# A change to a kernel

A Trainium2 kernel in raw Bass. Each change is traced through the code before it is run; then its result is given, and at the end why.

## The inputs

From the reference program:

~~~python
D_MODEL = 1024
BATCH = 1
SEQ = 512
DEPTH = 1
DEC_BATCH = 1
DEC_SEQ = 64
PAST_LEN = 128
CHUNK = 64
D_MIX = D_MODEL
POOL_WIDTH = D_MIX // 2
POOL_WINDOWS = (2, 4, 8, 16)
POOL_GROUPS = len(POOL_WINDOWS)
POOL_GROUP = POOL_WIDTH // POOL_GROUPS
POOL_HIST = max(POOL_WINDOWS) - 1
GLA_HEADS = 4
GLA_DV = (D_MIX - POOL_WIDTH) // GLA_HEADS
GLA_DK = GLA_DV // 2
GATE_RANK = 16
GATE_NORMALIZER = 16.0
N_IN = POOL_WIDTH + 2 * GLA_HEADS * GLA_DK + 2 * GLA_HEADS * GLA_DV + GATE_RANK
SPLITS = (POOL_WIDTH,
          POOL_WIDTH + GLA_HEADS * GLA_DK,
          POOL_WIDTH + 2 * GLA_HEADS * GLA_DK,
          POOL_WIDTH + 2 * GLA_HEADS * GLA_DK + GLA_HEADS * GLA_DV,
          POOL_WIDTH + 2 * GLA_HEADS * GLA_DK + 2 * GLA_HEADS * GLA_DV)
NUM_EXPERTS = 32
TOP_K = 4
EXPERT_FF = D_MODEL
SWIGLU_LIMIT = 7.0
SWIGLU_ALPHA = 1.702
MOE_BLOCK = 128
LN_EPS = 1e-5
RMS_EPS = 1e-6
kernel_name = "hybrid_pool_gla_moe_stream_step"
_drawn_inputs = setup_inputs
def setup_inputs(seed: int = 0) -> dict:
    key = jax.random.key(seed)
    ks = jax.random.split(key, 24)
    beta = (8.0 * DEPTH) ** -0.25
    nrm = lambda kk, shape, s: jax.random.normal(kk, shape, jnp.float32) * s
    return {
        "x_prompt": nrm(ks[0], (BATCH, SEQ, D_MODEL), 1.0),
        "x_sample": nrm(ks[1], (DEC_BATCH, DEC_SEQ, D_MODEL), 1.0),
        "state_pool": nrm(ks[2], (DEPTH, DEC_BATCH, POOL_HIST, POOL_WIDTH), 1.0),
        "state_gla": nrm(ks[3], (DEPTH, DEC_BATCH, GLA_HEADS, GLA_DK, GLA_DV), 1.0),
        "w_in": nrm(ks[4], (DEPTH, D_MODEL, N_IN), D_MODEL ** -0.5),
        "w_pool": nrm(ks[5], (DEPTH, POOL_GROUPS, POOL_GROUP, POOL_GROUP), POOL_GROUP ** -0.5),
        "pool_scale": 1.0 + nrm(ks[6], (DEPTH, POOL_WIDTH), 0.02),
        "w_gate_up": nrm(ks[7], (DEPTH, GATE_RANK, GLA_HEADS * GLA_DK), GATE_RANK ** -0.5),
        "b_gate": nrm(ks[8], (DEPTH, GLA_HEADS * GLA_DK), 0.01),
        "gla_norm_w": 1.0 + nrm(ks[9], (DEPTH, GLA_DV), 0.02),
        "w_out": nrm(ks[10], (DEPTH, D_MIX, D_MODEL), beta * D_MIX ** -0.5),
        "ln1_g": 1.0 + nrm(ks[11], (DEPTH, D_MODEL), 0.02),
        "ln1_b": nrm(ks[12], (DEPTH, D_MODEL), 0.01),
        "w_router": nrm(ks[13], (DEPTH, D_MODEL, NUM_EXPERTS), D_MODEL ** -0.5),
        "b_router": nrm(ks[14], (DEPTH, NUM_EXPERTS), 0.01),
        "w_gu": nrm(ks[15], (DEPTH, NUM_EXPERTS, D_MODEL, 2 * EXPERT_FF), D_MODEL ** -0.5),
        "b_gu": nrm(ks[16], (DEPTH, NUM_EXPERTS, 2 * EXPERT_FF), 0.01),
        "w_down": nrm(ks[17], (DEPTH, NUM_EXPERTS, EXPERT_FF, D_MODEL), beta * EXPERT_FF ** -0.5),
        "b_down": nrm(ks[18], (DEPTH, NUM_EXPERTS, D_MODEL), 0.01),
        "ln2_g": 1.0 + nrm(ks[19], (DEPTH, D_MODEL), 0.02),
        "ln2_b": nrm(ks[20], (DEPTH, D_MODEL), 0.01),
    }
def setup_inputs(seed=0):
    import zlib
    import numpy as np
    out = dict(_drawn_inputs(seed))
    spreads = {}
    factors = {'pool_scale': 2.768,
     'b_gate': 7.911,
     'b_router': 2.938,
     'b_gu': 8.0,
     'b_down': 8.0,
     'ln2_g': 2.834,
     'ln2_b': 5.898}
    for name, (base, spread) in spreads.items():
        noise = np.random.default_rng([zlib.crc32(name.encode()), seed]).standard_normal(out[name].shape)
        drawn = base * np.exp(spread * noise) if base else spread * noise
        out[name] = __import__('jax').numpy.asarray(drawn.astype(out[name].dtype))
    for name, factor in factors.items():
        out[name] = (out[name] * factor).astype(out[name].dtype)
    return out
~~~

## The kernel

This version passes the check below. Parts that the changes do not touch are left out, as marked.

~~~python
import concourse.bass as bass
from concourse import mybir
from contextlib import ExitStack
F32 = mybir.dt.float32
I32 = mybir.dt.int32
U32 = mybir.dt.uint32
F16 = mybir.dt.float16
ALU = mybir.AluOpType
ACT = mybir.ActivationFunctionType
AX = mybir.AxisListType
P = 128
D = 1024
KT = D // P
PROMPT, SAMPLE = 512, 64
TOK = PROMPT + SAMPLE
TILES = 5
ROWS = [P, P, P, P, SAMPLE]
RUN = 5
SHORT = 3
PLACES = PROMPT + SHORT + SAMPLE + 1
HOLD = PLACES // RUN
SPAN = P * RUN
CHUNK = 64
NCH = TOK // CHUNK
# ... lines 25 to 30 left out
E = 32
TOPK = 4
FF = 1024
BLK = 96
MAXB = -(-TOK // BLK)
# ... lines 36 to 42 left out
W_UP, X_UP = 1024.0, 256.0
ROW_BUFS = 4
BUFS = 8
DOWN = 1.0 / (W_UP * X_UP)
CLAMP = 80.0 * GATE_NORM
def build(nc, x_prompt, x_sample, state_pool, state_gla, w_in, w_pool, pool_scale, w_gate_up,
          b_gate, gla_norm_w, w_out, ln1_g, ln1_b, w_router, b_router, w_gu, b_gu, w_down,
          b_down, ln2_g, ln2_b, y_prompt, y_sample, pool_prompt, gla_prompt, pool_sample,
          gla_sample):
    with ExitStack() as ctx:
# ... lines 53 to 59 stand in the diff
                        wide[1][:, 512:1024]]
        h_dram = nc.dram_tensor("h_rows", (SPAN, D), F32, kind="Internal").ap()
        part_dram = nc.dram_tensor("part_rows", (TOPK * SPAN, D), F32, kind="Internal").ap()
        def slot(s, a, b):
            return ring[:, s * SLOT:(s + 1) * SLOT].rearrange("p (a b) -> p a b", a=a)
        cursor = [0]
        def take(n, at=None):
# ... lines 67 to 73 stand in the diff
        tri = take(P)
        iota1 = take(P)
        iota_e = take(E)
        wr_sb = take(KT * E).rearrange("p (k e) -> p k e", e=E)
        br_sb = take(E)
# ... lines 79 to 85 stand in the diff
        n_over = take(2)
        n_over_i = take(2).bitcast(I32)
        small = take(96)
        A = cursor[0]
        xh, xl = [take(KT * TOK // 2).bitcast(F16).rearrange("p (k t) -> p k t", k=KT) for _ in range(2)]
        ext = take(GROUPS * EXTW).rearrange("p (g t) -> p g t", g=GROUPS)
        qk_at = cursor[0]
        qk = take(4 * TOK).rearrange("p (m t) -> p m t", m=4)
        dec_at = cursor[0]
        G = take(2 * TOK).rearrange("p (m t) -> p m t", m=2)
        B = take(2 * TOK).rearrange("p (m t) -> p m t", m=2)
        X = take(2 * TOK).rearrange("p (m t) -> p m t", m=2)
        zeros = work[:, 19887:19887 + 512]
        r = take(TILES * 512).rearrange("p (t e) -> p t e", t=TILES)
        wglr = take(KT * RANK).rearrange("p (k r) -> p k r", k=KT)
        glr_hl = [take(KT * RANK // 2).bitcast(F16).rearrange("p (k r) -> p k r", k=KT) for _ in range(2)]
# ... lines 102 to 109 left out
        xn = ring[:, 6 * SLOT:6 * SLOT + TILES * D].rearrange("p (t d) -> p t d", t=TILES)
        o_nat = ring[:, 6 * SLOT + 5120:6 * SLOT + 7680].rearrange("p (t e) -> p t e", t=TILES)
        tail7 = 6 * SLOT + 5120
        glrT = ring[0:RANK, tail7:tail7 + TOK]
        wgu16 = ring[0:RANK, tail7 + TOK:tail7 + TOK + 256]
        aux = ring[0:7, tail7 + 1920:tail7 + 1920 + P]
        hist = ring[0:HIST, tail7 + 832:tail7 + 832 + 512]
        keep = ring[:, tail7 + 1344:tail7 + 1344 + TOK]
# ... lines 118 to 129 left out
        bguT = take((E + 1) * 16, A + PLACES).rearrange("p (e f) -> p e f", f=16)
        pick, pick_g = [take(TOPK * E, dec_at + 3456 + i * TOPK * E).rearrange("p (k e) -> p k e", k=TOPK)
                        for i in range(2)]
        hT = [take(KT * P, A + 2304 + i * KT * P).rearrange("p (k t) -> p k t", k=KT)
              for i in range(2)]
        oT = take(4 * TOK, qk_at).rearrange("p (m t) -> p m t", m=4)
        sig = take(TILES * 512, dec_at).rearrange("p (t e) -> p t e", t=TILES)
        lng = take(D, dec_at)
        lnb = take(D, dec_at + D)
        cursor[0] = A + 2304
        g1 = take(4 * BLK).rearrange("p (c s) -> p c s", c=4)
        u1 = take(4 * BLK).rearrange("p (c s) -> p c s", c=4)
        sg = take(4 * BLK).rearrange("p (c s) -> p c s", c=4)
# ... lines 143 to 156 stand in the diff
            return work[:, at:at + n // 2].bitcast(F16)
        end_tok = [small[0:BLK, 92 + i:93 + i] for i in range(2)]
        y31_hi = half_at(A, D)
# ... lines 160 to 174 stand in the diff
        whi, wlo = split_w[:BUFS], split_w[BUFS:]
        orow_at = cursor[0]
        bd = work[BLK:P, orow_at:orow_at + D]
        orow = take(D)[0:BLK, :]
        cur = take(2)
        cur_i = take(2).bitcast(I32)
        before = take(E * (MAXB - 1))
# ... lines 182 to 187 stand in the diff
        yt = run(2 * D)
        part = [run(2 * D + RUN * D * (j + 1)) for j in range(TOPK - 1)]
        assert 2 * D + 2 * RUN * D <= 3 * SLOT and 2 * D + 4 * RUN * D <= 6 * SLOT
        part.append(work[:, dec_at:dec_at + RUN * D].rearrange("p (t d) -> p t d", t=RUN))
        assert dec_at + RUN * D <= orow_at
# ... lines 193 to 201 left out
        dve_order, pool_order, act_order = sem("dve_order"), sem("pool_order"), sem("act_order")
# ... lines 203 to 228 left out
        zeroed, tok_known = sem("zeroed"), sem("tok_known")
# ... lines 230 to 234 left out
        square_done = sem("square_done")
        cnt_done = sem("cnt_done")
# ... lines 237 to 242 stand in the diff
        gate_free, gate_min = sem("gate_free"), sem("gate_min")
        up_free, up_clip, sig_done, gate_up = sem("up_free"), sem("up_clip"), sem("sig_done"), sem("gate_up")
# ... lines 245 to 255 left out
        def parts(p):
            at = PIECES[p][3] * SLOT
            return [ring[:, at + i * SLOT // 2:at + (i + 1) * SLOT // 2].bitcast(F16)
                    .rearrange("p (k n) -> p k n", k=KT) for i in range(2)]
# ... lines 260 to 286 left out
            def step(ins):
                ins.then_inc(s, 1)
                n[0] += 1
                eng.wait_ge(s, n[0])
            return step
        block = ctx.enter_context(nc.Block())
# ... lines 293 to 295 left out
        def packed(s, u):
            at = s * SLOT + (u % 4) * KT * P
            return ring[:, at:at + KT * P].rearrange("p (k n) -> p k n", k=KT)
# ... lines 299 to 307 left out
        def _(sp):
# ... lines 309 to 323 left out
            assert len(loads) == N_SMALL + N_LATER
            for p, (_, c, s, _) in enumerate(PIECES):
# ... lines 326 to 339 left out
            def load(e, i, s):
                src = w_gu[bass.ds(e, 1), i] if i < 4 else w_down[bass.ds(e, 1), i - 4]
# ... lines 342 to 392 left out
        def _(pool):
# ... lines 394 to 477 left out
            def scatter(n, p):
                if isinstance(n, int):
                    pool.wait_ge(dst_known, n + 1)
# ... lines 481 to 489 left out
            for n in range(E):
                if n + 2 < E:
                    gather(n + 2, (n + 2) % ROW_BUFS, n % 2)
                if n == 1:
                    pool.iota(tok_row, pattern=[[1, RUN], [RUN, HOLD]], base=0, channel_multiplier=0,
                              allow_small_or_imprecise_dtypes=True).then_inc(tok_known, 1)
# ... lines 496 to 513 left out
        def _(act):
# ... lines 515 to 534 left out
            def evac(i):
                kind, m, a, n = units[i]
                if kind == "v":
                    act.wait_ge(proj_ready, i + 1)
                    pb = unit_bank(i)
                    first = act.activation(v64[:, 2 * m, :], pb[0:64, :], ACT.Copy, scale=DOWN)
                    if n == P:
                        act.activation(v64[:, 2 * m + 1, :], pb[64:128, :], ACT.Copy, scale=DOWN)\
# ... lines 543 to 547 left out
            def split_hi(j):
# ... lines 549 to 553 left out
                act.activation(parts(p)[0][:, :, b * P:(b + 1) * P], src[:, :, b * P:(b + 1) * P], ACT.Copy,
                               scale=W_UP).then_inc(win_hi, 1)
            for t in range(TILES):
                n = ROWS[t]
                for b in range(2):
                    act.wait_ge(xT_filled, 2 * t + b + 1)
                    act.activation(xh[:, 4 * b:4 * b + 4, t * P:t * P + n], banks[b][:, 0:4 * P]
                                   .rearrange("p (k t) -> p k t", k=4)[:, :, 0:n], ACT.Copy, scale=X_UP)\
# ... lines 562 to 564 left out
            for i in range(END["gk"]):
                if i == 4:
                    act.wait_ge(small_in, 16 * N_SMALL)
                    act.activation(glr_hl[0], wglr, ACT.Copy, scale=W_UP).then_inc(glr_hi, 1)
# ... lines 569 to 578 left out
            act.activation(G, X, ACT.Exp, scale=1.0 / GATE_NORM).then_inc(act_order, 1)
            act.wait_ge(act_order, 2)
            act.activation(X, X, ACT.Exp, scale=-1.0 / GATE_NORM).then_inc(mid_exp, 1)
            evac(END["gk"] + 2)
            act.wait_ge(qd_done, 1)
            act.activation(G, B, ACT.Exp, scale=1.0 / GATE_NORM).then_inc(b_exp, 1)
            act.wait_ge(last_diff, 1)
            act.activation(X, X, ACT.Exp, scale=-1.0 / GATE_NORM).then_inc(last_exp, 1)
            for i in range(END["gk"] + 3, END["v"]):
                evac(i)
            def evac_kbl(f):
# ... lines 590 to 592 left out
                act.activation(kbln[:, c0:c0 + nc_, :], banks[f % 2][0:CHUNK, 0:256 * nc_]
                               .rearrange("p (c n) -> p c n", n=256), ACT.Copy).then_inc(kbl_out, 1)
            def evac_z(i):
                g, (a, n) = i // 2, ((0, 512), (512, 64))[i % 2]
                act.wait_ge(z_ready, i + 1 if i % 2 else i + 2)
                act.activation(ext[:, g, a:a + n], z_bank(i)[:, 0:n], ACT.Copy,
                               scale=auxT[:, 2 + g:3 + g]).then_inc(z_out, 1)
            def evac_o(i):
# ... lines 601 to 603 left out
                act.activation(o_nat[base:base + CHUNK, c // 2, :], banks[4 + i % 2][0:CHUNK, :], ACT.Copy)\
# ... lines 605 to 614 left out
            def evac_oT(t):
                n = ROWS[t]
                act.wait_ge(oT_ready, t + 1)
                act.activation(oT[:, :, t * P:t * P + n], banks[t % 2][:, 0:4 * P]
                               .rearrange("p (m t) -> p m t", m=4)[:, :, 0:n], ACT.Copy,
                               scale=auxT[:, 6:7]).then_inc(oT_out, 1)
            for t in range(TILES):
                evac_oT(t)
            def evac_hT(t):
# ... lines 624 to 626 left out
                for b in range(2):
                    act.wait_ge(hT_ready, 2 * t + b + 1)
                    act.activation(hT[t % 2][:, 4 * b:4 * b + 4, 0:n], banks[b][:, 0:4 * P]
                                   .rearrange("p (m t) -> p m t", m=4)[:, :, 0:n], ACT.Copy).then_inc(hT_out, 1)
# ... lines 631 to 638 left out
                n = ROWS[t]
                act.activation(small[0:n, 16:20], small[0:n, 0:4], ACT.Exp, bias=small[0:n, 8:9],
                               accum_out=small[0:n, 20:21]).then_inc(top_exp, 1)
# ... lines 642 to 649 stand in the diff
                act.wait_ge(unit_used, unit_done(n, u) - BUFS)
                act.activation(whi[u % BUFS], packed(s, u), ACT.Copy, scale=W_UP).then_inc(hi_done, 1)
            def swish(n, half):
                act.wait_ge(gate_min, n * 2 + (half + 1))
                act.wait_ge(hm_done, n * 2 + (half + 2))
                act.activation(sg, g1, ACT.Sigmoid, scale=SWISH).then_inc(sig_done, 1)
            def weigh(n, p):
                act.wait_ge(down_read, down_done(n))
                if not isinstance(n, int):
# ... lines 659 to 661 left out
                act.activation(orow, wide[1 if isinstance(n, int) else 0][0:BLK, :], ACT.Copy, scale=slots[p][:, 5:6])\
# ... lines 663 to 666 left out
            for n in range(E):
# ... lines 668 to 676 left out
                if n == 4:
                    act.wait_ge(bd_in, 16)
                    act.activation(y30_hi[BLK:P, :], bd, ACT.Copy)
                    act.activation(y31_hi[BLK:P, :], bd, ACT.Copy).then_inc(bd_hi, 1)
                if n + 2 < E:
                    weigh(n, n % ROW_BUFS)
                elif n + 1 < E:
                    act.wait_ge(down_read, down_done(n))
                    act.activation(y30_hi[0:BLK, :], wide[1][0:BLK, :], ACT.Copy, scale=slots[n % ROW_BUFS][:, 5:6])\
# ... lines 686 to 688 left out
            act.activation(gatesT[:, 0:PROMPT], bank[0][0:E, :], ACT.Copy).then_inc(gatesT_out, 1)
            act.activation(gatesT[:, PROMPT + SHORT:PROMPT + SHORT + SAMPLE], bank[1][0:E, 0:SAMPLE], ACT.Copy)\
               .then_inc(gatesT_out, 1)
            act.wait_ge(gatesT_out, 2)
            act.activation(hot30[BLK:P, :].rearrange("e (t p) -> e t p", t=RUN),
                           gatesT.rearrange("e (p t) -> e t p", t=RUN), ACT.Copy).then_inc(gates_hi, 1)
            act.wait_ge(down_read, down_done(E - 1))
            act.activation(y31_hi[0:BLK, :], wide[1][0:BLK, :], ACT.Copy, scale=slots[(E - 1) % ROW_BUFS][:, 5:6])\
# ... lines 697 to 708 left out
            for t in range(RUN):
                n = HOLD
                act.wait_ge(sum_ready, t + 1)
                act.activation(part[0][0:n, t, :], yt[0:n, t, :], ACT.Square, scale=D ** -0.5,
                               bias=small[0:n, 40 + t:41 + t], accum_out=small[0:n, 48 + t:49 + t]).then_inc(square_done, 1)
        @block.tensor
        def _(pe):
            def mm(out, w, x, start, stop):
                return pe.matmul(out, w, x, start=start, stop=stop, skip_group_check=True)
            pe.wait_ge(made, 1)
            for t in range(TILES):
                n = ROWS[t]
                pe.wait_ge(x_in[t], 16)
                for b in range(2):
# ... lines 723 to 725 left out
                    for k in range(4):
                        last = pe.transpose(banks[b][:, k * P:k * P + n],
                                            xn[0:n, t, (4 * b + k) * P:(4 * b + k + 1) * P], ident[0:n, 0:n])
                    last.then_inc(xT_filled, 1)
            pe.wait_ge(xT_out, 10)
            def unit_out(i):
# ... lines 732 to 743 left out
                if kind == "gk":
                    pe.wait_ge(proj_out, END["glr"])
                    last = mm(pb[:, 0:n], wgu16[:, m * P:(m + 1) * P], glrT[:, a:a + n], True, True)
                wh, wl = glr_hl if kind == "glr" else parts(KINDS.index(kind)) if kind != "gk" else (None, None)
                xs = slice(a, a + n)
                for k in range(KT if kind != "gk" else 0):
                    if kind in ("v", "r"):
                        mm(pb[0:n, :], xh[:, k, xs], wh[:, k, :], k == 0, False)
                        mm(pb[0:n, :], xh[:, k, xs], wl[:, k, :], False, False)
                        last = mm(pb[0:n, :], xl[:, k, xs], wh[:, k, :], False, k == KT - 1)
# ... lines 754 to 760 left out
            for i in range(END["v"]):
                if i == END["qk"]:
# ... lines 763 to 766 left out
                    pe.transpose(banks[0][:, 32:39], aux, ident[0:7, 0:7]).then_inc(xT_filled, 1)
# ... lines 768 to 796 left out
            def z_product(i):
# ... lines 798 to 805 left out
                mm(z_bank(i)[:, 0:n], wp_sb[:, g, :], ext[:, g, a:a + n], True, True).then_inc(z_ready, 1)
            def chunk(i):
# ... lines 808 to 823 left out
                for h in range(HEADS):
                    o = banks[4 + i % 2][0:CHUNK, h * DV:(h + 1) * DV]
                    mm(o, attT[:, c, h, :], v64[:, c, h * DV:(h + 1) * DV], True, False)
                    last = mm(o, qb[:, h, c * CHUNK:(c + 1) * CHUNK], S[:, h, :], False, True)
# ... lines 828 to 841 left out
            def mix(t, half):
# ... lines 843 to 846 left out
                for k in range(4 * half, 4 * half + 4):
                    w = ext[:, k, t * P:t * P + n] if k < 4 else oT[:, k - 4, t * P:t * P + n]
                    for c in range(2):
                        last = mm(wide[t % 2][0:n, c * 512:(c + 1) * 512], w,
                                  slot(4 + half, 4, 1024)[:, k % 4, c * 512:(c + 1) * 512],
                                  k == 0, k == KT - 1)
# ... lines 853 to 860 left out
            for t in range(TILES):
# ... lines 862 to 865 left out
                for m in range(4):
                    last = pe.transpose(banks[t % 2][:, m * P:m * P + n], o_nat[0:n, t, m * P:(m + 1) * P],
                                        ident[0:n, 0:n])
# ... lines 869 to 872 left out
            def hT_and_logits(t):
                n = ROWS[t]
                pe.wait_ge(h_done, t + 1)
                for b in range(2):
                    pe.wait_ge(hT_out, 2 * t - 1 + b) if t else pe.wait_ge(oT_out, TILES)
                    for k in range(4):
                        last = pe.transpose(banks[b][:, k * P:k * P + n],
                                            xn[0:n, t, (4 * b + k) * P:(4 * b + k + 1) * P], ident[0:n, 0:n])
# ... lines 881 to 884 left out
                for k in range(KT):
                    last = mm(banks[2][0:n, 0:E], hT[t % 2][:, k, 0:n], wr_sb[:, k, :], k == 0, k == KT - 1)
                last.then_inc(logit_ready, 1)
            def positions(t):
# ... lines 889 to 896 left out
                for s in range(t):
                    mm(o, ones[:, 0:n], member[:, s, :], s == 0, False)
                pe.wait_ge(routed, t + 1)
                mm(o, tri[0:n, 0:n], member[0:n, t, :], t == 0, True).then_inc(pos_ready, 1)
# ... lines 901 to 916 left out
            def table(m, e):
                pe.wait_ge(hot_ready, m + 1)
                if not isinstance(m, int) or m > 0:
                    pe.wait_ge(table_copied, m)
                if not isinstance(m, int) or m > 1:
                    pe.wait_ge(gT_out, m * 2 - 2)
                if isinstance(m, int) and m == 1:
# ... lines 924 to 943 stand in the diff
            def unit(n, u, q):
                half, which = u // 8, (u // 4) % 2
# ... lines 946 to 950 left out
                if u == 8 and not isinstance(n, int):
# ... lines 952 to 954 left out
                for k in range(KT):
                    mm(o, whi[u % BUFS][:, k, :], xhi[q][:, k, :], k == 0, False)
                    mm(o, whi[u % BUFS][:, k, :], xlo[q][:, k, :], False, False)
                    last = mm(o, wlo[u % BUFS][:, k, :], xhi[q][:, k, :], False, k == KT - 1)
                last.then_inc(unit_used, 1)
            def down(n, s, got):
                if isinstance(n, int):
# ... lines 962 to 965 left out
                for k in range(KT):
# ... lines 967 to 970 left out
                    for c in range(2):
                        last = mm(wide[1 if isinstance(n, int) else 0][0:BLK, c * 512:(c + 1) * 512], hm[:, k, :],
                                  w[:, k % 4, c * 512:(c + 1) * 512], k == 0, k == KT - 1)
# ... lines 974 to 977 left out
            for n in range(E):
# ... lines 979 to 984 left out
                if n + 1 == E:
                    for t in range(TILES):
                        o = bank[0][0:E, t * P:(t + 1) * P] if t < 4 else bank[1][0:E, 0:SAMPLE]
                        last = pe.transpose(o, gates[0:ROWS[t], t, :], ident[0:ROWS[t], 0:ROWS[t]])
# ... lines 989 to 1008 left out
            def half(t, lhs, rhs, start):
                for c in range(2):
                    mm(wide[t % 2][0:HOLD, c * 512:(c + 1) * 512], lhs[:, t * HOLD:(t + 1) * HOLD],
                       rhs[:, c * 512:(c + 1) * 512], start, False)
            def known(t):
                if t >= 2:
                    pe.wait_ge(sum_sent, t - 1)
                half(t, hot30, y30_hi, True)
                half(t, hot30, y30_lo, False)
                if t == 0:
                    pe.wait_ge(part_in[TOPK - 1], 16)
                for c in range(2):
                    mm(wide[t % 2][0:HOLD, c * 512:(c + 1) * 512], ident[0:HOLD, 0:HOLD],
                       part[TOPK - 1][0:HOLD, t, c * 512:(c + 1) * 512], False, False)
            def last_known(t):
                half(t, hot31, y31_hi, False)
                for c in range(2):
                    last = mm(wide[t % 2][0:HOLD, c * 512:(c + 1) * 512], hot31[0:BLK, t * HOLD:(t + 1) * HOLD],
# ... lines 1027 to 1040 left out
        def _(dve):
            step = in_order(dve, dve_order)
            dve.wait_ge(made, MADE)
            step(dve.reciprocal(rcnt, rcnt))
# ... lines 1045 to 1051 stand in the diff
                    dve.wait_ge(xT_hi, 2 * t + b + 1)
                    dve.scalar_tensor_tensor(xl[:, 4 * b:4 * b + 4, t * P:t * P + n], banks[b][:, 0:4 * P]
                                             .rearrange("p (k t) -> p k t", k=4)[:, :, 0:n], X_UP,
                                             xh[:, 4 * b:4 * b + 4, t * P:t * P + n], ALU.mult, ALU.subtract)\
                       .then_inc(xT_out, 1)
            def split_lo(j):
# ... lines 1058 to 1060 left out
                dve.scalar_tensor_tensor(lo[:, :, c], slot(PIECES[p][2], 8, 512)[:, :, c], W_UP, hi[:, :, c],
# ... lines 1062 to 1065 left out
            dve.scalar_tensor_tensor(glr_hl[1], wglr, W_UP, glr_hl[0], ALU.mult, ALU.subtract).then_inc(glr_lo, 1)
# ... lines 1067 to 1078 left out
            for m in range(2):
                step(dve.tensor_tensor_scan(B[:, m, :], keep, G[:, m, :], 0.0, ALU.mult, ALU.add))
# ... lines 1081 to 1130 left out
            def state(i, c):
# ... lines 1132 to 1135 left out
                for h in range(HEADS):
                    last = dve.scalar_tensor_tensor(S_new[:, h, :], S_old[:, h, :], decay[:, h, c:c + 1],
                                                    banks[i % 2][0:DK, h * DV:(h + 1) * DV], ALU.mult, ALU.add)
                last.then_inc(s_done, 1)
                dve.wait_ge(s_done, i + 1)
            def norm(t):
# ... lines 1142 to 1147 left out
                step(dve.tensor_reduce(stats[0:n, 32:36], sq.rearrange("p (h e) -> p h e", h=HEADS), AX.X, ALU.add))
                dve.tensor_scalar(stats[0:n, 4 * t:4 * t + 4], stats[0:n, 32:36], 1.0 / DV, RMS_EPS,
                                  ALU.mult, ALU.add).then_inc(ms_ready, 1)
# ... lines 1151 to 1165 left out
            def moments(v, n, t, eps):
# ... lines 1167 to 1170 left out
                dve.tensor_scalar(small[0:n, 48 + t:49 + t], mean[:, 1:2], eps, None, ALU.add)\
                   .then_inc(var_ready, 1)
            def normalize(v, n, t, g, b, turn):
# ... lines 1174 to 1176 left out
                return dve.scalar_tensor_tensor(v, v, small[0:n, 48 + t:49 + t], b[0:n, :], ALU.mult, ALU.add)
            def route(t):
# ... lines 1179 to 1183 left out
                step(dve.tensor_tensor(lg, banks[2][0:n, 0:E], br_sb[0:n, :], ALU.add))
# ... lines 1185 to 1189 left out
                mem, gate = member[0:n, t, :], gates[0:n, t, :]
# ... lines 1191 to 1193 left out
                dve.tensor_reduce(mem, each.rearrange("p k e -> p e k"), AX.X, ALU.add).then_inc(routed, 1)
# ... lines 1195 to 1199 left out
                step(dve.tensor_reduce(gate, each_g.rearrange("p k e -> p e k"), AX.X, ALU.add))
                step(dve.tensor_scalar(info[0:n, t, 0:E, 0], gate, W_UP, None, ALU.mult))
                step(dve.scalar_tensor_tensor(info[0:n, t, 0:E, 1], gate, W_UP, info[0:n, t, 0:E, 0],
                                              ALU.mult, ALU.subtract))
                step(dve.tensor_tensor_scan(info[0:n, t, 0:E, 2], ones[0:n, 0:E], mem, -float(TOPK + 1),
                                            ALU.mult, ALU.add))
            def rank_tile(t):
# ... lines 1207 to 1209 left out
                step(dve.scalar_tensor_tensor(rank[0:n, t, 0:E], o, 1.0, member[0:n, t, :], ALU.add, ALU.mult))
                dve.nop().then_inc(ranked, 1)
            dve.wait_ge(ln_in, 32)
            for t in range(TILES):
# ... lines 1214 to 1216 left out
                dve.scalar_tensor_tensor(v, v, ALPHA, wide[t % 2][0:n, :], ALU.mult, ALU.add)\
# ... lines 1218 to 1228 left out
            dve.sem_inc(out_ready, 1)
            dve.sem_inc(unit_used, BUFS)
# ... lines 1231 to 1236 stand in the diff
                step(dve.tensor_reduce(n_over[:, 0:1], over.rearrange("p e j -> p (e j)"), AX.X, ALU.add))
                dve.tensor_copy(n_over_i[:, 0:1], n_over[:, 0:1]).then_inc(cnt_done, 1)
                dve.wait_ge(cnt_done, 1)
            def onehot(m, e, first=None):
                if not isinstance(m, int) or m > 0:
                    dve.wait_ge(table_ready, m)
                if first is not None:
                    dve.tensor_scalar(small[:, 59:64], rank[:, :, bass.ds(e, 1)].rearrange("p t a -> p (t a)"),
                                      first, None, ALU.subtract).then_inc(ov_place, 1)
                    dve.wait_ge(ov_place, m - (E - 1))
                for t in range(TILES):
                    n = ROWS[t]
                    place = rank[0:n, t, bass.ds(e, 1)] if first is None else small[0:n, 59 + t:60 + t]
                    last = dve.tensor_scalar(hot[0:n, t, :], iota16[0:n, :], place, 1.0 / W_UP,
                                             ALU.is_equal, ALU.mult)
                last.then_inc(hot_ready, 1)
            def rows_of(m, q, last):
                dve.wait_ge(table_ready, m + 1)
# ... lines 1255 to 1265 stand in the diff
                dve.wait_ge(dst_found, m + 1)
                dve.scalar_tensor_tensor(dst_i[q], slots[q][:, 2:3], SPAN * W_UP, dst_f, ALU.mult, ALU.add)\
                   .then_inc(dst_known, 1)
                if isinstance(m, int) and m >= E - 2:
                    dve.tensor_scalar(end_tok[m - (E - 2)], slots[q][:, 3:4], W_UP, float(PLACES), ALU.mult, ALU.add)\
                       .then_inc(end_tok_known, 1)
            def end_hot(i):
                dve.wait_ge(end_tok_known, i + 1)
                dve.tensor_scalar((hot30, hot31)[i][0:BLK, :], tok_row, end_tok[i], None, ALU.is_equal)\
                   .then_inc(end_hot_made, 1)
            def act_half(n, half, e):
                dve.wait_ge(unit_used, unit_done(n, 8 * half + 3))
                gb = bank[2] if half == 0 else wide[0][:, 0:512]
                ub = bank[3] if half == 0 else wide[0][:, 512:1024]
                def bias(c):
                    b = bguT[:, bass.ds(e, 1), c:c + 4].rearrange("p a c -> p (a c)").unsqueeze(2)
# ... lines 1282 to 1284 left out
                dve.scalar_tensor_tensor(g1, tile(gb), DOWN, bias(4 * half), ALU.mult, ALU.add)\
# ... lines 1286 to 1289 left out
                dve.scalar_tensor_tensor(u1, tile(ub), DOWN, bias(8 + 4 * half), ALU.mult, ALU.add)\
# ... lines 1291 to 1296 left out
                dve.scalar_tensor_tensor(u1, u1, 1.0, g1, ALU.add, ALU.mult).then_inc(gate_up, 1)
                dve.wait_ge(gate_up, n * 2 + (half + 1))
                dve.wait_ge(down_read, n * 2 + 4)
                dve.tensor_tensor(hm[:, 4 * half:4 * half + 4, :], u1, sg, ALU.mult).then_inc(hm_done, 1)
# ... lines 1301 to 1308 stand in the diff
                dve.wait_ge(hi_done, n * 16 + (u + 1))
                dve.wait_ge(unit_used, unit_done(n, u) - BUFS)
                dve.scalar_tensor_tensor(wlo[u % BUFS], packed(s, u), W_UP, whi[u % BUFS],
                                         ALU.mult, ALU.subtract).then_inc(split_done, 1)
            onehot(0, 0)
            rows_of(0, 0, None)
            dve.wait_ge(late_in, 16)
# ... lines 1316 to 1321 stand in the diff
                lo(0, u, piece_slot(0, u // 4))
            rows_of(1, 1, None)
            for u in range(6, BUFS):
                lo(0, u, piece_slot(0, u // 4))
            for n in range(E):
                if n + 2 < E:
                    onehot(n + 2, n + 2)
                for u in range(BUFS, 14):
                    lo(n, u, piece_slot(n, u // 4))
                    if n == E - 1 and u == BUFS + 1:
                        dve.wait_ge(y30_high, 1)
                        dve.scalar_tensor_tensor(y30_lo[0:BLK, :], wide[1][0:BLK, :], slots[(E - 2) % ROW_BUFS][:, 5:6],
                                                 y30_hi[0:BLK, :], ALU.mult, ALU.subtract).then_inc(out_ready, 1)
                act_half(n, 0, n)
                if n + 2 < E:
                    rows_of(n + 2, (n + 2) % ROW_BUFS, n - 2 if n >= 2 else None)
                if n == 1:
                    counts()
                if n == 5:
                    dve.wait_ge(bd_hi, 1)
# ... lines 1342 to 1358 stand in the diff
                              hot30[BLK:P, :].rearrange("e (t p) -> e t p", t=RUN), ALU.subtract).then_inc(gates_lo, 1)
            more = dve.value_load(n_over_i[0:1, 0:1], min_val=0, max_val=E)
            with dve.If(more > 0):
# ... lines 1362 to 1365 left out
                dve.tensor_tensor_scan(before, val_one, flat, 0.0, ALU.mult, ALU.add).then_inc(ov_setup, 1)
# ... lines 1367 to 1369 left out
                with dve.Fori(0, more) as b:
                    dve.wait_ge(down_read, down_done(b + (E - 1)))
                    number = iota1[:, bass.ds(b, 1)]
# ... lines 1373 to 1377 left out
                    hold(dve, ov_known, b + 1)
                    e = dve.value_load(cur_i[0:1, 0:1], min_val=0, max_val=E - 1)
# ... lines 1380 to 1385 stand in the diff
                        lo(b + E, u, u // 4)
                    act_half(b + E, 1, e)
            def add(j):
                dve.wait_ge(part_in[j], 16)
                step(dve.tensor_tensor(yt[0:HOLD], yt[0:HOLD], part[j][0:HOLD], ALU.add))
            dve.wait_ge(h_in, 16)
            add(0)
            add(1)
            dve.wait_ge(y31_high, 1)
            dve.scalar_tensor_tensor(y31_lo[0:BLK, :], wide[1][0:BLK, :], slots[(E - 1) % ROW_BUFS][:, 5:6],
                                     y31_hi[0:BLK, :], ALU.mult, ALU.subtract).then_inc(last_weighed, 1)
            add(2)
            def total(t):
# ... lines 1399 to 1401 left out
                dve.scalar_tensor_tensor(v, wide[t % 2][0:n, :], 1.0, v, ALU.mult, ALU.add,
                                         accum_out=small[0:n, 24 + t:25 + t]).then_inc(sum_sent, 1)
                dve.wait_ge(sum_sent, t + 1)
                dve.tensor_scalar(small[0:n, 40 + t:41 + t], small[0:n, 24 + t:25 + t], -1.0 / D ** 1.5, None, ALU.mult)\
                   .then_inc(sum_ready, 1)
                step(dve.tensor_scalar(small[0:n, 30 + t:31 + t], small[0:n, 24 + t:25 + t], -1.0 / D, None, ALU.mult))
            def normal(t):
# ... lines 1409 to 1411 left out
                step(dve.scalar_tensor_tensor(v, v, small[0:n, 30 + t:31 + t], g2n[0:n, :], ALU.add, ALU.mult))
                dve.wait_ge(std_ready, TILES + t + 1)
                dve.scalar_tensor_tensor(v, v, small[0:n, 48 + t:49 + t], b2n[0:n, :], ALU.mult, ALU.add)\
# ... lines 1415 to 1426 left out
def kernel(**inputs):
# ... lines 1428 to 1433 left out
    laid["w_gu"] = np.asarray(inputs["w_gu"]).reshape(E, KT, P, 2, 2, 4, P).transpose(0, 4, 3, 2, 5, 1, 6)\
        .reshape(E, 4, P, SLOT)
    laid["w_down"] = np.asarray(inputs["w_down"]).reshape(E, 2, 4, P, D).transpose(0, 1, 3, 2, 4)\
        .reshape(E, 2, P, SLOT)
    laid["b_gu"] = np.asarray(inputs["b_gu"]).reshape(E, 16, P).transpose(2, 0, 1)
    for name in ("ln2_g", "ln2_b"):
        laid[name] = np.broadcast_to(np.asarray(inputs[name]).reshape(1, D), (P, D))
# ... lines 1441 to 1449 left out
~~~

## The check

Each version is built for the chip and then run in the instruction-level simulator with its race detector on. The run must end, and the outputs must be finite and agree with the reference within bounds. A version can fail by a data race, a semaphore race, a deadlock, NaN or inf, wrong values, a read of memory that it has not written, or a refusal by the build. The simulator fills memory that was never written with NaN and refuses most reads of bytes that still belong to an earlier tile.

## Change 1, to the kernel above

~~~diff
--- before.py
+++ after.py
@@ -53,7 +53,7 @@
         def sem(name):
             return ctx.enter_context(nc.semaphore(name))
         ring = ctx.enter_context(nc.sbuf_tensor("ring", [P, RING * SLOT], F32))
-        work = ctx.enter_context(nc.sbuf_tensor("work", [P, 20408], F32))
+        work = ctx.enter_context(nc.sbuf_tensor("work", [P, 20440], F32))
         bank = [ctx.enter_context(nc.psum_tensor(f"bank{i}", [P, 512], F32)) for i in range(4)]
         wide = [ctx.enter_context(nc.psum_tensor(f"wide{i}", [P, 1024], F32)) for i in range(2)]
         banks = bank + [wide[0][:, 0:512], wide[0][:, 512:1024], wide[1][:, 0:512],
@@ -67,7 +67,7 @@
             if at is None:
                 at = cursor[0]
                 cursor[0] += n
-                assert cursor[0] <= 20408, cursor[0]
+                assert cursor[0] <= 20440, cursor[0]
             return work[:, at:at + n]
         ident = take(P)
         ones = take(P)
@@ -79,7 +79,6 @@
         rank = take(TILES * (E + 1)).rearrange("p (t e) -> p t e", t=TILES)
         info = take(TILES * (E + 1) * 2).bitcast(F16).rearrange("p (t e c) -> p t e c", t=TILES, c=4)
         gates = take(TILES * E).rearrange("p (t e) -> p t e", t=TILES)
-        iota16 = take(BLK // 2).bitcast(F16)
         member = take(TILES * E).rearrange("p (t e) -> p t e", t=TILES)
         count = take(E)
         over = take(E * (MAXB - 1)).rearrange("p (e j) -> p e j", e=E)
@@ -143,14 +142,16 @@
         hm = take(KT * BLK).rearrange("p (k s) -> p k s", k=KT)
         assert cursor[0] <= A + KT * TOK
         cursor[0] = A + KT * TOK
-        hot = take(TILES * BLK // 2).bitcast(F16).rearrange("p (t s) -> p t s", t=TILES)
+        hot = take(TILES * P // 2).bitcast(F16).rearrange("p (t s) -> p t s", t=TILES)
+        found = [take(4) for _ in range(ROW_BUFS)]
         slots = [take(8)[0:BLK, :] for _ in range(ROW_BUFS)]
-        tok_i = [take(1).bitcast(I32)[0:BLK, :] for _ in range(ROW_BUFS)]
+        tok_i = [take(1).bitcast(I32) for _ in range(ROW_BUFS)]
         dst_i = [take(1).bitcast(I32)[0:BLK, :] for _ in range(ROW_BUFS)]
         dst_f = take(1)[0:BLK, :]
+        gatesT = work[BLK:P, cursor[0]:cursor[0] + PLACES]
         tok_row = take(PLACES)[0:BLK, :]
-        gatesT = work[BLK:P, cursor[0]:cursor[0] + PLACES]
-        xg = take(D)[0:BLK, :]
+        xg = take(D)
+        used = take(P)
         def half_words(n, a):
             return take(n).bitcast(F16).rearrange("p (a b) -> p a b", a=a)
         def half_at(at, n):
@@ -160,15 +161,14 @@
         y30_hi, y30_lo = half_at(A + PLACES + 528, D), half_at(A + PLACES + 528 + D // 2, D)
         assert PLACES + 528 + D <= 2304 and D // 2 <= PLACES
         hot31 = half_at(A + 2304 + 12 * BLK + KT * BLK, PLACES)
-        assert 2304 + 20 * BLK + PLACES // 2 <= KT * TOK
+        iota16 = half_at(A + 2304 + 20 * BLK + PLACES // 2, P)
+        assert 2304 + 20 * BLK + PLACES // 2 + P // 2 <= KT * TOK
         xhi0, xlo0 = [half_words(KT * BLK // 2, KT) for _ in range(2)]
         y31_lo = half_at(cursor[0], D)
         xhi1, xlo1 = [half_words(KT * BLK // 2, KT) for _ in range(2)]
         xhi, xlo = [xhi0, xhi1], [xlo0, xlo1]
         assert D // 2 <= KT * BLK
         split_w = [half_words(KT * P // 2, KT) for _ in range(2)]
-        hot30 = half_at(cursor[0], PLACES)
-        cursor[0] += PLACES // 2
         assert cursor[0] <= dec_at, (cursor[0], dec_at)
         cursor[0] = dec_at
         split_w += [half_words(KT * P // 2, KT) for _ in range(2 * BUFS - 2)]
@@ -182,6 +182,8 @@
         val_e = take(E * (MAXB - 1))
         val_b = take(E * (MAXB - 1))
         val_one = take(E * (MAXB - 1))
+        hot30 = half_at(cursor[0], PLACES)
+        take(PLACES // 2)
         g2n, b2n = ring[:, 0:D], ring[:, D:2 * D]
         def run(at):
             return ring[:, at:at + RUN * D].rearrange("p (t d) -> p t d", t=RUN)
@@ -237,6 +239,7 @@
         states_out = sem("states_out")
         hot_ready, table_ready, rows_known = sem("hot_ready"), sem("table_ready"), sem("rows_known")
         table_copied, dst_found, dst_known = sem("table_copied"), sem("dst_found"), sem("dst_known")
+        sel_ready = sem("sel_ready")
         gathered = [sem(f"gathered{i}") for i in range(2)]
         gT_ready, gT_hi, gT_out = sem("gT_ready"), sem("gT_hi"), sem("gT_out")
         hi_done, unit_used = sem("hi_done"), sem("unit_used")
@@ -642,8 +645,8 @@
             def rows_hi(m, q):
                 for b in range(2):
                     act.wait_ge(gT_ready, m * 2 + (b + 1))
-                    act.activation(xhi[q][:, 4 * b:4 * b + 4, :], bank[b][:, 0:4 * BLK]
-                                   .rearrange("p (k s) -> p k s", k=4), ACT.Copy, scale=X_UP).then_inc(gT_hi, 1)
+                    act.activation(xhi[q][:, 4 * b:4 * b + 4, :], bank[b]
+                                   .rearrange("p (k s) -> p k s", k=4)[:, :, 0:BLK], ACT.Copy, scale=X_UP).then_inc(gT_hi, 1)
             def hi(n, u, s, got):
                 if u % 4 == 0:
                     act.wait_ge(slot_in[s], got)
@@ -924,20 +927,23 @@
                     pe.wait_ge(gT_out, 2)
                     for t in range(TILES):
                         n = ROWS[t]
-                        mm(bank[0][:, 448:448 + E], ones[0:n, :], member[0:n, t, :], t == 0, t == TILES - 1)
+                        mm(bank[3][:, 448:448 + E], ones[0:n, :], member[0:n, t, :], t == 0, t == TILES - 1)
                 for t in range(TILES):
                     n = ROWS[t]
-                    last = mm(bank[0][0:BLK, 480:484], hot[0:n, t, :], info[0:n, t, bass.ds(e, 1), :],
+                    last = mm(bank[3][:, 480:484], hot[0:n, t, :], info[0:n, t, bass.ds(e, 1), :],
                               t == 0, t == TILES - 1)
                 last.then_inc(table_ready, 1)
             def rows(m, q, got, tables):
+                pe.wait_ge(table_copied, tables)
+                if not isinstance(m, int) or m > 0:
+                    pe.wait_ge(dst_known, m)
+                mm(bank[3][0:BLK, 484:488], used[:, 0:BLK], found[m % ROW_BUFS if isinstance(m, int) else 0], True, True)\
+                    .then_inc(sel_ready, 1)
                 pe.wait_ge(gathered[q], got)
-                pe.wait_ge(table_copied, tables)
                 for b in range(2):
                     for k in range(4):
-                        last = pe.transpose(bank[b][:, k * BLK:(k + 1) * BLK],
-                                            xg[:, (4 * b + k) * P:(4 * b + k + 1) * P],
-                                            ident[0:BLK, 0:BLK])
+                        last = pe.transpose(bank[b][:, k * P:(k + 1) * P],
+                                            xg[:, (4 * b + k) * P:(4 * b + k + 1) * P], used)
                     last.then_inc(gT_ready, 1)
             gate_bank = [bank[2], wide[0][:, 0:512]]
             up_bank = [bank[3], wide[0][:, 512:1024]]
@@ -1045,7 +1051,6 @@
             step(dve.memset(info, 0.0))
             step(dve.tensor_scalar(info[:, :, :, 3], small[:, 54:54 + TILES].unsqueeze(2).to_broadcast([P, TILES, E + 1]),
                                    float(PLACES), None, ALU.subtract))
-            step(dve.tensor_copy(iota16, iota1[:, 0:BLK]))
             for t in range(TILES):
                 n = ROWS[t]
                 for b in range(2):
@@ -1231,6 +1236,17 @@
             route(TILES - 1)
             rank_tile(TILES - 2)
             rank_tile(TILES - 1)
+            step(dve.memset(iota16, -1.0))
+            four = ident.rearrange("p (g d) -> p g d", d=4)
+            step(dve.tensor_copy(used[:, 0:BLK].rearrange("p (g d) -> p g d", d=3), four[:, :, 0:3]))
+            step(dve.tensor_copy(used[:, BLK:P].rearrange("p (g d) -> p g d", d=1), four[:, :, 3:4]))
+            from_rank = iota1[:, 0:BLK].rearrange("p (d x a c e) -> p d x a c e", d=3, x=2, a=2, c=4)
+            to_place = iota16.rearrange("p (a b c e d) -> p a b c e d", a=2, b=2, c=4, e=2)
+            for b in range(2):
+                for odd in range(2):
+                    for a in range(2):
+                        step(dve.tensor_copy(to_place[:, a, b, :, odd, 0:3].rearrange("p c d -> p d c"),
+                                             from_rank[:, :, b ^ odd, a, :, odd]))
             def counts():
                 for j in range(MAXB - 1):
                     step(dve.tensor_scalar(over[:, :, j], count, float(BLK * (j + 1)), None, ALU.is_gt))
@@ -1255,11 +1271,14 @@
                 if last is not None:
                     dve.wait_ge(scattered, last * 16 + 16)
                 if isinstance(m, int) and m == 1:
-                    step(dve.tensor_copy(count, bank[0][:, 448:448 + E]))
-                dve.tensor_copy(slots[q][:, 0:4], bank[0][0:BLK, 480:484]).then_inc(table_copied, 1)
+                    step(dve.tensor_copy(count, bank[3][:, 448:448 + E]))
+                dve.tensor_copy(found[q], bank[3][:, 480:484]).then_inc(table_copied, 1)
                 dve.wait_ge(table_copied, m + 1)
-                dve.tensor_scalar(tok_i[q], slots[q][:, 3:4], W_UP, float(PLACES), ALU.mult, ALU.add)\
+                dve.tensor_scalar(tok_i[q], found[q][:, 3:4], W_UP, float(PLACES), ALU.mult, ALU.add)\
                    .then_inc(rows_known, 1)
+            def places_of(m, q):
+                dve.wait_ge(sel_ready, m + 1)
+                step(dve.tensor_copy(slots[q][:, 0:4], bank[3][0:BLK, 484:488]))
                 dve.tensor_scalar(dst_f, slots[q][:, 3:4], W_UP, float(PLACES + TOPK * SPAN), ALU.mult, ALU.add)\
                    .then_inc(dst_found, 1)
                 dve.tensor_tensor(slots[q][:, 5:6], slots[q][:, 0:1], slots[q][:, 1:2], ALU.add)
@@ -1301,8 +1320,8 @@
             def rows_lo(m, q):
                 for b in range(2):
                     dve.wait_ge(gT_hi, m * 2 + (b + 1))
-                    dve.scalar_tensor_tensor(xlo[q][:, 4 * b:4 * b + 4, :], bank[b][:, 0:4 * BLK]
-                                             .rearrange("p (k s) -> p k s", k=4), X_UP,
+                    dve.scalar_tensor_tensor(xlo[q][:, 4 * b:4 * b + 4, :], bank[b]
+                                             .rearrange("p (k s) -> p k s", k=4)[:, :, 0:BLK], X_UP,
                                              xhi[q][:, 4 * b:4 * b + 4, :], ALU.mult, ALU.subtract)\
                        .then_inc(gT_out, 1)
             def lo(n, u, s):
@@ -1316,6 +1335,7 @@
             for u in range(3):
                 lo(0, u, piece_slot(0, u // 4))
             rows_lo(0, 0)
+            places_of(0, 0)
             lo(0, 3, piece_slot(0, 0))
             onehot(1, 1)
             for u in range(4, 6):
@@ -1342,17 +1362,17 @@
                     dve.tensor_tensor(y30_lo[BLK:P, :], bd, y30_hi[BLK:P, :], ALU.subtract).then_inc(bd_split, 1)
                 if n == 6:
                     dve.memset(gatesT, 0.0).then_inc(gatesT_zero, 1)
-                if n == E - 2:
-                    dve.wait_ge(tok_known, 1)
-                    end_hot(0)
-                    end_hot(1)
                 for u in range(14, 16):
                     lo(n, u, piece_slot(n, u // 4))
                 act_half(n, 1, n)
                 if n + 1 < E:
                     rows_lo(n + 1, (n + 1) % 2)
+                    places_of(n + 1, (n + 1) % ROW_BUFS)
                     for u in range(BUFS):
                         lo(n + 1, u, piece_slot(n + 1, u // 4))
+            dve.wait_ge(tok_known, 1)
+            end_hot(0)
+            end_hot(1)
             dve.wait_ge(gates_hi, 1)
             dve.tensor_tensor(hot31[BLK:P, :].rearrange("e (t p) -> e t p", t=RUN),
                               gatesT.rearrange("e (p t) -> e t p", t=RUN),
@@ -1380,6 +1400,7 @@
                     onehot(b + E, e, cur[:, 1:2])
                     rows_of(b + E, 0, b + (E - 3))
                     rows_lo(b + E, 0)
+                    places_of(b + E, 0)
                     for u in range(16):
                         if u == 14:
                             act_half(b + E, 0, e)
~~~

### Trace

1. The hunks in order.
   - `work` grows from 20408 to 20440 columns, with its assert.
   - `iota16` leaves the block before `A`.
   - `hot` widens to 128 places. `found` is new, `tok_i` and `xg` take 128 partitions, `gatesT` moves beside `tok_row`, and `used` is new.
   - `iota16` returns after `hot31`, and `hot30` moves behind `val_one`.
   - `sel_ready` is new.
   - `rows_hi` and `rows_lo` read 128-wide blocks, cut to 96.
   - The table and counts move from `bank[0]` to `bank[3]`. `rows` gains a selecting matmul into `bank[3][0:BLK, 484:488]` and transposes through `used`.
   - `iota16` and `used` are built after `rank_tile`.
   - `rows_of` is split and `places_of` is added, called for block 0, in the static loop and in the overflow `Fori`.
   - `end_hot` moves behind the static loop.

2. Space. The takes before `A` sum to 1987 old, 1939 new. From `hot` to the first two `split_w` the total was 240+32+4+4+1+580+1024+1536+1024+290 = 4735. It is now 320+16+32+4+4+1+580+1024+128+1536+1024 = 4669, so the `dec_at` assert has more room.
   The tail behind `dec_at` is 14*512+1024+4+160+480 = 8836, plus 290 for `hot30`, so its end rises by 290-48 = 242 columns. The old assert gives 4*EXTW >= 2431, so EXTW >= 608. At 608 the new end is 1939+4608+2432+2304+8836+290 = 20409. EXTW up to 615 fits 20440; its definition is left out.
   `SLOT` is 4096 floats, and `xn`/`o_nat` reach 6*SLOT+7680, so at least 8 slots. With 8, the ring is 131072 bytes and `work` 81760, together 212832. The Trainium skill's SBUF page gives about 208 KiB usable, so next to nothing remains if RING is 8.

3. Is the new place numbering a one-to-one map? `used` columns 0..95 are identity columns 4g+d, d in 0..2; columns 96..127 are 4g+3. In `from_rank`, 96 = 3*2*2*4*2, and in `to_place`, 128 = 2*2*4*2*4. The eight copies run over `b`, `odd`, `a`. For fixed `odd`, `x = b ^ odd` takes both values. Thus 8*12 = 96 distinct ranks land on 96 distinct places with p%4 < 3, and the rest hold -1. Static ranks are `(o+1)*member`, not negative, so -1 matches nothing there. In an overflow block a rank less `first` can be -1, but such rows land in places whose transposed columns 96..127 are cut by `0:BLK`, and the selection takes only `used[:, 0:BLK]`. The values close.

4. Who writes the new operands first? `iota16` occupies A+4514..A+4578, inside the old `xl`, past `hT` (to A+4352) and `hot31` (to A+4514). DVE reaches the memset after `rank_tile(4)`, behind PE's projections and mixes. Every writer of `iota16` and `used` goes through `step`, before `onehot(0, 0)` raises `hot_ready`, which PE awaits. `found[q]` is covered by `pe.wait_ge(table_copied, tables)`, provided the unseen `tables` counts that block. Operands start at partitions 0 or 96, and PSUM is touched only by PE, ACT and DVE. These close.

5. `bank[3]` also holds the half-0 up products, columns 0..383. Does a table's start flag spoil an open up group? Each `unit` runs its whole k loop before its increment, so a table or selecting matmul falls between closed groups; clearing bits leaves data.
   Does `places_of(n+1)` meet units 4..7 of n+1? Its copy goes through `step` before `lo(n+1, 4)` on DVE, whose split those units need. For n=0 it precedes `lo(0, 3)`. That closes.

6. Does `rows_of(1, 1)` meet unit(0, 4)? DVE issues `lo(0, 4)` and `lo(0, 5)`, and only then copies `bank[3][:, 448:480]` and `[:, 480:484]`. If PE's table(1) stands before the static units, unit(0, 4) can start after `lo(0, 4)` and write the same bank while the copies read it. The skill's PSUM page counts a collision by bank and quadrant, whichever columns. PE's call order and the unit's waits (lines 946 to 950, 979 to 984) are left out. If table(1) stands between units 5 and 6, the order is complete. With four units to run first, the copies would probably win in time. This stays a possible race.

7. New waits in the static loop. `rows(m)` awaits `dst_known` m, raised by `places_of(m-1)`, an iteration earlier on DVE. `places_of(m)` awaits `sel_ready` m+1, raised by PE before the transposes that feed `rows_lo(m)`. Scatter n awaits `dst_known` n+1, now raised before the units of n, for n=0 before `lo(0, 3)`. No cycle here. The moved `end_hot` calls need `end_tok_known` 2, given by `places_of(30)` and `places_of(31)`, both issued before the loop ends.

8. The overflow call: `places_of(b + E, 0)` sits inside `with dve.If(more > 0)` and `dve.Fori(0, more)`. Its first compute line is `step(dve.tensor_copy(slots[q][:, 0:4], bank[3][0:BLK, 484:488]))`. The helper does `ins.then_inc(s, 1)`, `n[0] += 1`, `eng.wait_ge(s, n[0])`. The number `n[0]` is a Python count advanced once while the body is written. The semaphore advances once per executed trip.
   Does other loop code use `step`? `rows_of` does so only for integer m == 1, `onehot` uses `ov_place`, and the old tail of `rows_of` used `dst_found`. The printed loop code had kept `step` out of the runtime body.

9. Trips by hand. Let the count be N before the block.
   - `more` = 0: the If body is skipped, `dve_order` stays N, but Python holds N+1. The next step is in `add(0)`: it raises the semaphore to N+1 and waits for N+2. Nothing else printed increments it, so DVE stops for ever.
   - `more` = 1: N+1 matches, so this case passes.
   - `more` = 2: the second trip's wait is already met, so `dst_f` may read `slots` before the copy lands, and every later step is one short of a real wait.
   No printed Else makes up the missing increment.

10. What is `more`? 576 tokens choose 4 of 32 experts, a mean of 72 each. `n_over` counts thresholds 96, 192 and so on that are passed. For random routing the spread is about sqrt(576*0.125*0.875) = 8, so 96 is three spreads away. The router bias is about 0.03 against logits of about 1. For 32 experts the expected number above 96 is a few hundredths, so zero is by far the likeliest, and the skipped body is the path taken.

11. Ranking. The bank question of step 6 depends on unseen PE order. The missing `dve_order` increment follows from printed lines whenever no expert exceeds 96 rows. The forecast is a hang of DVE at the first `step` after the conditional, in `add(0)`, with output totals behind it never reached.

Verdict before the run: it deadlocks (chance of passing: 8 in 100).

### Result

The version failed with a data race.

~~~text
PsumBankConflict: PSUM bank conflict (core 0): DVE READ(bank3) and the earlier PE WRITE(bank3) both use PSUM bank 3, partitions 0-31, and nothing orders them: the earlier instruction is PE instruction #1234 and engine DVE is only synchronized with PE instructions through #1214.
Prior Instruction I-4515 :  PE Matmult out=[dt.float32@bank3_set:[[512, 128], [1, 96]]] in=[dt.float16@work_set+18656:[[40880, 128], [1, 96]], dt.float16@work_set+25382:[[40880, 128], [1, 128]]] start_tensor_calc=False stop_tensor_calc=False tile_size=(128, 128) tile_position=(0, 0) 
Current Instruction I-19891 : DVE TensorCopy wait:S[table_ready]>=2 out=[dt.float32@work_set+1647:[[20440, 128], [1, 32]]] in=[dt.float32@bank3_set+448:[[512, 128], [1, 32]]]  update:S[dve_order]++1
~~~

## Trying a fix

Step 6 found this. DVE's `count` copy, wait `table_ready` >= 2, is ordered through PE #1214; PE #1234 already writes `bank[3]` from column 0, as `unit(0, 4)` does. Counts and tables need `bank[0]`, whose transposes await `table_copied`. Step 8's `step` inside `Fori` is mended too.

~~~diff
--- before.py
+++ after.py
@@ -240,5 +240,5 @@
         hot_ready, table_ready, rows_known = sem("hot_ready"), sem("table_ready"), sem("rows_known")
         table_copied, dst_found, dst_known = sem("table_copied"), sem("dst_found"), sem("dst_known")
-        sel_ready = sem("sel_ready")
+        sel_ready, sel_copied = sem("sel_ready"), sem("sel_copied")
         gathered = [sem(f"gathered{i}") for i in range(2)]
         gT_ready, gT_hi, gT_out = sem("gT_ready"), sem("gT_hi"), sem("gT_out")
@@ -928,8 +928,8 @@
                     for t in range(TILES):
                         n = ROWS[t]
-                        mm(bank[3][:, 448:448 + E], ones[0:n, :], member[0:n, t, :], t == 0, t == TILES - 1)
+                        mm(bank[0][:, 448:448 + E], ones[0:n, :], member[0:n, t, :], t == 0, t == TILES - 1)
                 for t in range(TILES):
                     n = ROWS[t]
-                    last = mm(bank[3][:, 480:484], hot[0:n, t, :], info[0:n, t, bass.ds(e, 1), :],
+                    last = mm(bank[0][:, 480:484], hot[0:n, t, :], info[0:n, t, bass.ds(e, 1), :],
                               t == 0, t == TILES - 1)
                 last.then_inc(table_ready, 1)
@@ -1272,6 +1272,6 @@
                     dve.wait_ge(scattered, last * 16 + 16)
                 if isinstance(m, int) and m == 1:
-                    step(dve.tensor_copy(count, bank[3][:, 448:448 + E]))
-                dve.tensor_copy(found[q], bank[3][:, 480:484]).then_inc(table_copied, 1)
+                    step(dve.tensor_copy(count, bank[0][:, 448:448 + E]))
+                dve.tensor_copy(found[q], bank[0][:, 480:484]).then_inc(table_copied, 1)
                 dve.wait_ge(table_copied, m + 1)
                 dve.tensor_scalar(tok_i[q], found[q][:, 3:4], W_UP, float(PLACES), ALU.mult, ALU.add)\
@@ -1279,5 +1279,6 @@
             def places_of(m, q):
                 dve.wait_ge(sel_ready, m + 1)
-                step(dve.tensor_copy(slots[q][:, 0:4], bank[3][0:BLK, 484:488]))
+                dve.tensor_copy(slots[q][:, 0:4], bank[3][0:BLK, 484:488]).then_inc(sel_copied, 1)
+                dve.wait_ge(sel_copied, m + 1)
                 dve.tensor_scalar(dst_f, slots[q][:, 3:4], W_UP, float(PLACES + TOPK * SPAN), ALU.mult, ALU.add)\
                    .then_inc(dst_found, 1)
~~~

The passing kernel already ordered tables and transposes within `bank[0]`: a table awaits `gT_out`, the transposes await `table_copied`. Reusing columns 448 to 483 is therefore safe in time. Only the selection stays in `bank[3]`, read before `lo(n, 4)`. `sel_copied` counts `m + 1` in static and runtime blocks alike, so a skipped body costs nothing. Left open are the unseen place of `rows` near the last blocks, the widened gather and space. Success is likelier than not. Chance of passing: 72 in 100.

The patched version passed the check.

The pass confirms that this order satisfies the check; the patched version was not run on a chip. It cures the bank fault and gives up the table's and counts' move to `bank[3]`, while the selection stays there. "Counts and tables need `bank[0]`" is too strong: no other placement or added wait was tried. The `sel_copied` hunk was not tested alone, so the hang it mends is unproven by any run.

## Why change 1 failed

The Trainium skill's PSUM page gives the deciding rule: two engines on one bank and quadrant collide even at disjoint columns. A chip overlapping the two would raise `PSUM_COLLISION` and could read wrong values. Before the change, the next PE writers of the table's bank, the following `table` and the transposes of `rows`, waited on `table_copied`; that wait does not hold back `unit(0, 4)`, which writes `bank[3]`.

The trace in hindsight. Step 6 found the right pair, then weakened it with "the copies would probably win in time". Its picture of four units to run first was also wrong: one unit is 24 matmuls, and the writer is only 20 PE instructions past the last one that DVE is synchronized with. Timing is no order. The printed `lo(0, 4)` and `lo(0, 5)` ahead of `rows_of(1, 1)` mean that no printed wait on DVE's split holds `unit(0, 4)` behind the copies. Whether PE puts `table(1)` before that unit stands in left-out lines; the numbers in the message show that it does. Step 11 then ranked a later hang first, though `add(0)` stands after the whole static loop.

Step 5 closed `bank[3]` too early. It tested PE groups and `places_of`, but not `table(n + 2)` against the `tile(ub)` read in `act_half(n, 0)`. The printed `gT_out` waits in `table` track the readers of `bank[0]`, not that read; whether PE order covers it was not run, and with the table back in `bank[0]` the question falls away.

The `step` fault of steps 8 and 9 follows from the code when `more` is 0, but no run showed it. The patched version does not have it: `places_of` uses `sel_copied` with `m + 1`.

To carry over. When a change moves a result to another PSUM bank, list the new bank's other writers and readers on every engine. For each pair on two engines that shares a quadrant, find the wait, or the chain of waits and queue order, that orders it, in the warm-up trips too. Waits made for the old bank's users need not cover the new bank's, and likely timing closes nothing.
